# A change to a kernel

A Trainium2 kernel in raw Bass. Each change is traced through the code before it is run; then its result is given, and at the end why.

## The inputs

From the reference program:

~~~python
D_MODEL = 1024
BATCH = 1
SEQ = 256
DEPTH = 2
CHUNK = 64
N_MEM = 256
EPS = 1e-6
MASK_VALUE = -1e30
D_MIX = D_MODEL
HG_HEADS = 4
HG_DIM = D_MIX // 4 // HG_HEADS
D_A = HG_HEADS * HG_DIM
D_B = D_MIX // 4
CONV_W = 3
CONV_GROUPS = 4
D_C = D_MIX - D_A - D_B
MLA_HEADS = 8
MLA_V = D_C // MLA_HEADS
MLA_NOPE = 64
MLA_ROPE = 32
Q_LORA = D_MODEL // 4
KV_LORA = D_MODEL // 8
ROPE_THETA = 10000.0
Q_BLOCK = 128
SPLIT_SIZES = (D_A, D_A, D_A, D_A, D_B, D_B, D_B, Q_LORA, KV_LORA, MLA_ROPE)
D_IN = 4 * D_A + 3 * D_B + Q_LORA + KV_LORA + MLA_ROPE
XA_HEADS = 4
XA_DIM = D_MODEL // XA_HEADS
N_GROUPS = 4
EXPERTS_PER_GROUP = 8
N_EXPERTS = N_GROUPS * EXPERTS_PER_GROUP
TOP_K = 2
D_EXPERT = D_MODEL // 4
kernel_name = 'hybrid_chunk_causal_block'
~~~

The reference program's inputs, by name, type and shape:

~~~text
x: float32 [1, 256, 1024]
mem: float32 [1, 256, 1024]
positions: int32 [1, 256]
norm_mix: float32 [2, 1024]
w_in: float32 [2, 1024, 2208]
hgrn_lower_bounds: float32 [2, 256]
hgrn_norm: float32 [2, 64]
conv_w: float32 [2, 3, 256]
conv_norm: float32 [2, 256]
mla_q_norm: float32 [2, 256]
mla_w_uq: float32 [2, 256, 768]
mla_kv_norm: float32 [2, 128]
mla_w_ukv: float32 [2, 128, 1024]
mla_out_norm: float32 [2, 512]
w_out: float32 [2, 1024, 1024]
norm_cross: float32 [2, 1024]
norm_mem: float32 [2, 1024]
xa_wq: float32 [2, 1024, 1024]
xa_wk: float32 [2, 1024, 1024]
xa_wv: float32 [2, 1024, 1024]
xa_wo: float32 [2, 1024, 1024]
norm_ffn: float32 [2, 1024]
router_group_w: float32 [2, 1024, 4]
router_group_b: float32 [2, 4]
router_expert_w: float32 [2, 4, 1024, 8]
router_expert_b: float32 [2, 4, 8]
expert_w_gate: float32 [2, 32, 1024, 256]
expert_w_up: float32 [2, 32, 1024, 256]
expert_w_down: float32 [2, 32, 256, 1024]
final_norm: float32 [1024]
~~~

## The kernel

This version passes the check below. Parts that the changes do not touch are left out, as marked.

~~~python
from contextlib import ExitStack
import numpy as np
import concourse.bass as bass
from concourse import mybir
# ... lines 5 to 10 stand in the diff
P = 128
L = 2
S = 256
D = 1024
# ... lines 15 to 20 stand in the diff
MH, NOPE, ROPE, MV = 8, 64, 32, 64
QK = NOPE + ROPE
QROWS = NOPE + 2 * ROPE
KV_COLS = 128 + 2 * ROPE
# ... lines 25 to 30 stand in the diff
RING = 6
UNIT = 4096
LEVELS = 5
UNIT_DMAS = 1
# ... lines 35 to 51 left out
def unit_width(n):
    name, w, n0, n1, rows = UNITS[n]
    chunks = {"uq": 2, "ukv": 1}.get(name, KC)
    return chunks * (n1 - n0)
UNIT_AT = [0]
# ... lines 57 to 59 left out
UNITS_PER_QUAD = 6
STEP_UNITS = QUADS_PER_STEP * UNITS_PER_QUAD
DRAIN = 6
# ... lines 63 to 66 left out
MOE_STEPS = NE // QUAD // QUADS_PER_STEP
# ... lines 68 to 83 left out
    for at, unit in enumerate(units_in_use_order(lay)):
# ... lines 85 to 104 left out
    return next(n for n, use in enumerate(EARLY_USES) if use[:2] == (lay, k))
# ... lines 106 to 117 left out
RING_ORDER, LATER_ROUNDS_AT = [(0, name) for name in FIRST_KEYS_VALUES + OTHERS], []
# ... lines 119 to 124 left out
RING_AT = {unit: n for n, unit in enumerate(RING_ORDER)}
HALVED_BEHIND = ("xout1", 0)
def halved(n):
    before = RING_ORDER[n - RING][1] if RING <= n < len(RING_ORDER) else None
# ... lines 129 to 135 stand in the diff
TABLE_W = _at
PARAMS = {}
_at = 0
for _name, _w in [("gains", 4 * KC), ("g_hgrn", 1), ("g_conv", 2), ("g_lat", 3), ("g_out", 4), ("w_conv", 6), ("lb_raw", 2)]:
    PARAMS[_name] = (_at, _w)
# ... lines 141 to 146 stand in the diff
    def put(name, value):
        a, w = TABLES[name]
        t[:, a:a + w] = value
# ... lines 150 to 158 stand in the diff
    freq = np.float32(10000.0) ** (-np.arange(half, dtype=np.float32) * np.float32(2.0) / np.float32(ROPE))
    put("invfreq", freq[i % half][:, None])
    sine = i // ROPE % 2 == 1
    put("sinsign", np.where(sine & (i % ROPE < half), -1.0, 1.0)[:, None])
    put("quarter", np.where(sine, 0.0, 0.25)[:, None])
# ... lines 164 to 173 left out
LAYER_JOBS = [("mix_xt0", "V", 0), ("mix_xt1", "V", 1), ("mix_xt2", "V", 2), ("mix_xt3", "V", 0),
# ... lines 175 to 180 left out
              ("ms0", "V", 1), ("ms1", "V", 2), ("ms2", "V", 3), ("ms3", "V", 4), ("ms4", "V", 5), ("ms5", "V", 6),
              ("mt0", "A", 3), ("mt1", "A", 4), ("mt2", "A", 5), ("mt3", "A", 6), ("mt4", "A", 3), ("mt5", "A", 4),
              ("mo0", "A", 5), ("mo1", "A", 6), ("mss0", "A", 4), ("mss1", "A", 5), ("xv3", "A", 3),
              ("out0", "V", 7), ("out1", "V", 0), ("out2", "V", 1), ("cross_xt0", "V", 5), ("cross_xt1", "V", 6), ("out3", "V", 2),
              ("xq0", "A", 3), ("xq1", "A", 4), ("cross_xt2", "V", 7), ("cross_xt3", "V", 0), ("xs0", "A", 5), ("xs1", "A", 6),
# ... lines 186 to 192 stand in the diff
JOBS = [(0, *job) for job in KEY_VALUE_JOBS + LAYER_JOBS[4:]]
JOBS += [(0, *job) for job in PLACES]
JOBS += [(1, name, "A", 3) for name in NEXT_IN_QUAD.values()]
JOBS += [(1, *job) for job in MIX_INPUTS[:3] + [("xv2", "A", 3)] + MIX_INPUTS[3:] + LAYER_JOBS[4:] + PLACES]
INDEX = {(lay, name): n for n, (lay, name, _, _) in enumerate(JOBS)}
def emptied(lay, name):
    n = INDEX[lay, name]
    return sum(who == JOBS[n][2] for _, _, who, _ in JOBS[:n + 1])
def last_in_bank(n):
    return max((m for m in range(n) if JOBS[m][3] == JOBS[n][3]), default=None)
def hybrid_trunk(nc, tables, level_masks, a, out):
    with ExitStack() as ctx:
        def sb(name, shape, dt=F32, stack=ctx):
            return stack.enter_context(nc.sbuf_tensor(name, shape, dt))
# ... lines 207 to 222 left out
        w_rout = sb("w_rout", [P, KC, NG + NE])
        b_rout = sb("b_rout", [P, NG + NE])
        ropeT = sb("ropeT", [P, 2, S])
        def pm(lay, name):
            x, w = PARAMS[name]
            return ptab[:, lay, x:x + w]
# ... lines 229 to 235 stand in the diff
        nt = sb("nt", [P, 2])
        minus_half = sb("minus_half", [P, 2])
        mem_rs = sb("mem_rs", [P, 2])
        rounds_f = sb("rounds_f", [P, 1])
        rounds_i = sb("rounds_i", [P, 1], I32)
        def tb(name):
            x, w = TABLES[name]
            return tab[:, x:x + w]
# ... lines 244 to 277 left out
        with ExitStack() as st:
# ... lines 279 to 281 left out
            fT = pT.rearrange("p t h s -> p (t h s)").rearrange("p (c s) -> p c s", c=KC)
            xsm = sb("xsm", [P, 64], F32, st)
        with ExitStack() as st:
            sb("early_rest_experts", [P, EARLY_REST], F32, st)
            hn = sb("hn", [P, T, KC, P], F32, st)
            xT = sb("xT", [P, KC, P], F32, st)
            yy = sb("yy", [P, D], F32, st)
            sel = sb("sel", [P, T, QUAD, SLOTS], F32, st)
            comb = sb("comb", [P, T, QUAD, SLOTS], F32, st)
# ... lines 291 to 297 stand in the diff
            later_place = sb("later_place", [P, T, NE], F32, st)
        behind_mixer = TABLES["blk64"][0]
        last_gain = [ropeT.rearrange("p a s -> p (a s)"), tab[:, behind_mixer:behind_mixer + D // 2]]
# ... lines 301 to 312 stand in the diff
        pe_job, act_emptied, dve_emptied = sem("pe_job"), sem("act_emptied"), sem("dve_emptied")
        of_experts = ["rounds", "sel_written", "comb_written", "m_gather", "m_up", "m_turn", "m_down", "m_scatter",
                      "xt_ready", "silu", "hid_ready", "turned", "ya_ready", "yv_ready"]
        EXPERTS = [{n: sem(f"{n}{lay}") for n in of_experts} for lay in range(L)]
        LATER_ROUNDS = [{n: sem(f"later_{n}{lay}") for n in of_experts[1:] + ["places_moved"]} for lay in range(L)]
# ... lines 318 to 360 left out
        def _(sp):
# ... lines 362 to 375 left out
            def static_unit(base, n):
                lay, name = RING_ORDER[n]
                slot = n % RING
                of, before = RING_ORDER[n - RING] if n >= RING else (lay, None)
# ... lines 380 to 431 left out
            first = fixed_units[0, UNIT_AT[0]:UNIT_AT[1]].rearrange("(p h x) -> p h x", p=P, h=2)
            for n in range(2):
                half = slice(n * KC // 2 * S, (n + 1) * KC // 2 * S)
# ... lines 435 to 469 left out
        def _(pe):
# ... lines 471 to 473 left out
            ident = tb("ident")
            def wait_emptied(of, name):
                who = JOBS[INDEX[of, name]][2]
                pe.wait_ge(act_emptied if who == "A" else dve_emptied, emptied(of, name))
            def begin(name, of=None):
                of = lay if of is None else of
                n = INDEX[of, name]
                m = last_in_bank(n)
                if m is not None:
                    wait_emptied(JOBS[m][0], JOBS[m][1])
                return bank[JOBS[n][3]]
            def opened(name):
                return bank[JOBS[INDEX[lay, name]][3]]
            def after(name):
                wait_emptied(lay, name)
# ... lines 489 to 568 left out
            def free_unit(name, of=None):
                pe.wait_ge(pe_job, INDEX[lay if of is None else of, name] + 1)
                pe.sem_inc(unit_free, 1)
# ... lines 572 to 579 left out
            def freed(buffer):
                return unit_free if buffer is None else early_free
            def gather(E, q):
                pe.wait_ge(E["sel_written"], q + 1)
                for half in range(2):
                    for c in range(4):
                        for t in range(T):
# ... lines 587 to 601 stand in the diff
                        for e in range(QUAD):
                            mm = pe.matmul(bank[2][32 * e:32 * e + 32, :], xT[:, 2 * n + c, 32 * e:32 * e + 32],
                                           w[:, e, :, c], start=(n == 0 and c == 0), stop=(n == 3 and c == 1), tile_position=(0, 32 * e))
                        if first and n == 0 and c == 0:
                            mm.then_inc(half_free, 1)
                        if n == 0 and c == 0 and free_before is not None:
                            pe.wait_ge(E["m_down"], q * 2)
                            pe.sem_inc(free_before, 1)
                    if n == 3:
                        mm.then_inc(E["m_up"], 1)
                    else:
                        mm.then_inc(freed(buffer), 1)
            def turn(E, q, odd, free_up, behind_job=None):
# ... lines 615 to 617 left out
                pe.sem_inc(free_up, 1)
# ... lines 619 to 625 left out
            def down(E, q, base, units, behind_job=None, next_gathered=False, halves=(0, 1)):
                pe.wait_ge(E["turned"], q + 1)
                for n in halves:
                    number, buffer, loads = units[n]
                    if next_gathered:
                        pe.wait_ge(E["xt_ready"], (q + 1) * 2 + (n + 1))
# ... lines 632 to 657 left out
            def keep_busy(into, n):
                for _ in range(n):
                    pe.matmul(bank[into][:, 0:P], ident, tb("before"), start=True, stop=True)
# ... lines 661 to 692 left out
            for lay in range(L):
# ... lines 694 to 939 left out
                def raw_transposes(t, n):
                    wait_emptied(lay, f"xout{2 * t + n}")
                    o = begin(f"ffn_xt{2 * t + n}")
                    for c in range(4):
                        mm = pe.transpose(o[:, c * P:c * P + P], h[:, t, (4 * n + c) * P:(4 * n + c + 1) * P], ident)
                    mm.then_inc(pe_job, 1)
                def router(o, t, n):
                    after(f"ffn_xt{2 * t + n}")
# ... lines 948 to 953 stand in the diff
                to_rows("xout", oT, base, 1, 1, range(3))
                pe.wait_ge(M["params"], in_layer(lay, "params", 32))
                o = begin("router0")
                router(o, 0, 0)
                router(o, 0, 1).then_inc(pe_job, 1)
                raw_transposes(1, 0)
# ... lines 960 to 976 stand in the diff
                pe.matmul(o[:, 0:NE], tb("before"), chosen[:, 1], start=False, stop=True).then_inc(pe_job, 1)
# ... lines 978 to 985 stand in the diff
                def later_rounds(S, r):
                    with pe.If(r > 1):
                        with pe.Fori(MOE_STEPS, r * MOE_STEPS) as step:
                            base_j = pe.snap(ring_base)
                            pe.reg_add(ring_base, ring_base, LOADED * STEP_UNITS // RING)
                            for g in range(QUADS_PER_STEP):
                                q = step * QUADS_PER_STEP + (g - QUADS)
                                at = LATER_ROUNDS_AT[lay] + g * UNITS_PER_QUAD
# ... lines 994 to 996 left out
                                down(S, q, base_j, [(at + n, None, 0) for n in range(4, 6)])
                                pe.wait_ge(S["m_down"], q * 2 + 2)
                                pe.sem_inc(unit_free, 1)
# ... lines 1000 to 1006 stand in the diff
                        pe.matmul(o[:, 0:NE], tb("ones"), chosen[:, 1], start=False, stop=True).then_inc(pe_job, 1)
                    if q == 1:
                        pe.wait_ge(h_moved, 2 * T * (lay + 1))
                    if q and q != DRAIN:
# ... lines 1011 to 1024 left out
                    if q + 1 == DRAIN:
# ... lines 1026 to 1028 left out
                        pe.sem_inc(freed(units_of(q, 5, 6)[0][1]), 1)
# ... lines 1030 to 1062 left out
                pe.sem_inc(freed(units_of(q, 5, 6)[0][1]), 1)
        @block.scalar
        def _(act):
# ... lines 1066 to 1068 left out
                return 1
            def settle():
                act.wait_ge(M["act_step"], steps[0])
            def job(name, of=None):
# ... lines 1073 to 1078 stand in the diff
                        act.wait_ge(dve_emptied, emptied(lay, f"{ready}{2 * t + n}"))
                    half = slice(n * D // 2, (n + 1) * D // 2)
                    act.activation(junk[:, half], src[:, t, half], ACT.Square, scale=D ** -0.5,
                                   accum_out=ss[:, 2 * t + n:2 * t + n + 1]).then_inc(M["sumsq"], 1)
            def sum_squares_by_halves(junk, of=None):
                for n in range(2):
                    half = slice(n * D // 2, (n + 1) * D // 2)
                    for t in range(T):
                        if of is not None:
                            act.wait_ge(EXPERTS[of]["m_scatter"], 4 * (QUADS - 1) + (2 * n + t + 1))
                        act.activation(junk[:, t, half], h[:, t, half] if of is None else sums(t, n)[:, :], ACT.Square, scale=D ** -0.5,
                                       accum_out=ss[:, 2 * t + n:2 * t + n + 1]).then_inc(M["sumsq"], 1)
            def first_rstd(k, t):
                act.wait_ge(M["meansq"], in_layer(lay, "meansq", k + t + 1))
                act.activation(nt[:, t:t + 1], ms[:, t:t + 1], ACT.Ln).then_inc(M["act_step"], tick())
                settle()
# ... lines 1095 to 1101 stand in the diff
            def copy_out(name, dst, src=None, of=None):
                o = job(name, of)
                act.activation(dst, o[:, :] if src is None else src(o), ACT.Copy).then_inc(act_emptied, 1)
            def keep_memory(of, name):
# ... lines 1106 to 1110 left out
                else:
                    o = job(name, 0)
                    for t in range(T):
                        act.activation(vv[:, t, S * n:S * n + S], o[:, t * S:(t + 1) * S], ACT.Copy,
                                       scale=mem_rs[:, t:t + 1]).then_inc(M["act_step"], tick())
                    settle()
                    act.sem_inc(act_emptied, 1)
            def group_rstd(name, dst, n, done):
                o = job(name)
                act.activation(dst, o[:, :], ACT.Ln, bias=tb("eps"), scale=1.0 / n).then_inc(act_emptied, 1)
                act.wait_ge(act_emptied, emptied(lay, name))
                act.activation(dst, dst, ACT.Exp, scale=-0.5).then_inc(done, 1)
# ... lines 1123 to 1125 left out
            act.dma_start(ptab[:, :, :], a["params"][:, :, :]).then_inc(params_in, 16)
            load_tables(LN_EXP_TABLES)
            act.wait_ge(lb_x, 1)
            act.activation(lb_tmp[:, 0:L], lb_tmp[:, 0:L], ACT.Exp).then_inc(lb_x, 1)
            mrow = kT.rearrange("p c s -> p (c s)").rearrange("p (t d) -> p t d", t=T)
            act.wait_ge(mem_in, 16)
            act.dma_start(mkT[:, 1].bitcast(I32), a["positions"].broadcast_to([P, S])).then_inc(positions_in, 16)
# ... lines 1133 to 1141 left out
            for lay in range(L):
# ... lines 1143 to 1215 left out
                for t, mp in enumerate((mp0, mp1)):
                    act.wait_ge(M["mla_neg"], in_layer(lay, "mla_neg", t + 1))
                    for k in range(MH):
                        x = 8 * t + k
                        act.activation(mp[:, k], mp[:, k], ACT.Exp, bias=small[:, x:x + 1],
                                       accum_out=small[:, 16 + x:17 + x]).then_inc(M["mla_exp"], 1)
# ... lines 1222 to 1233 left out
                if lay == L - 1:
                    for n in range(2):
                        row = a["final_norm"].rearrange("(l d) -> l d", l=2)[n:n + 1]
                        act.dma_start(last_gain[n], row.broadcast_to([P, D // 2])).then_inc(last_gain_in, 16)
# ... lines 1238 to 1243 left out
                def exponentials(t):
                    for n in range(2 * t, 2 * t + 2):
                        act.wait_ge(M["x_max"], in_layer(lay, "x_max", n + 1))
                        o = job(f"xs{n}")
                        for k in range(2):
                            x = 2 * n + k
                            i = act.activation(pr[:, n // 2, 2 * (n % 2) + k], o[:, k * S:(k + 1) * S], ACT.Exp, bias=xsm[:, x:x + 1],
                                               scale=XD ** -0.5, accum_out=xsm[:, 8 + x:9 + x])
                            i.then_inc(M["x_exp"], 1)
                        act.wait_ge(M["x_exp"], in_layer(lay, "x_exp", 2 * n + 2))
                        act.sem_inc(act_emptied, 1)
# ... lines 1255 to 1261 left out
                exponentials(1)
                keep_turned(1)
                def start_sums(t, n):
                    act.wait_ge(dve_emptied, emptied(lay, f"xout{2 * t + n}"))
# ... lines 1266 to 1284 stand in the diff
                    act.activation(hid[:, :], bank[2][:, 0:FE], ACT.Silu).then_inc(E["silu"], 1)
                def keep_turns(E, q, odd):
                    act.wait_ge(E["m_turn"], q + 1)
                    act.activation(turned[:, 2 * odd:2 * odd + 4].rearrange("p c s -> p (c s)"), bank[2][:, :], ACT.Copy).then_inc(E["turned"], 1)
                def first_outputs(E, q):
                    act.wait_ge(E["m_down"], q * 2 + 1)
                    act.activation(yy[:, 0:512], bank[0][:, :], ACT.Copy).then_inc(E["ya_ready"], 1)
                def second_outputs(E, q):
                    act.wait_ge(E["m_down"], q * 2 + 2)
                    act.activation(yy[:, 512:1024], bank[1][:, :], ACT.Copy).then_inc(E["yv_ready"], 1)
# ... lines 1295 to 1327 left out
        def _(dve):
# ... lines 1329 to 1332 left out
            def settle():
                dve.wait_ge(M["dve_step"], steps[0])
            def st(i):
                i.then_inc(M["dve_step"], tick())
            def job(name):
                n = INDEX[lay, name]
                dve.wait_ge(pe_job, n + 1)
                return bank[JOBS[n][3]]
            def gone(i):
                i.then_inc(dve_emptied, 1)
# ... lines 1343 to 1345 left out
                dve.tensor_scalar(ms[:, t:t + 1], ss[:, 2 * t:2 * t + 1], ss[:, 2 * t + 1:2 * t + 2], EPS, ALU.add, ALU.add).then_inc(M["meansq"], 1)
                dve.wait_ge(M["meansq"], in_layer(lay, "meansq", k + t + 1))
                st(dve.tensor_scalar(minus_half[:, t:t + 1], ms[:, t:t + 1], -0.5, None, ALU.mult))
            def refine(k, t):
                col = slice(t, t + 1)
# ... lines 1351 to 1360 left out
            def keep_transposes(prefix, gain, t, halves=(0, 1)):
                for n in halves:
                    o = job(f"{prefix}_xt{2 * t + n}")
                    gone(dve.tensor_tensor((fT if prefix == "ffn" else uT)[:, 4 * n:4 * n + 4, t * P:t * P + P], o[:, :].rearrange("p (c s) -> p c s", c=4),
                                           gains[:, gain, 4 * n:4 * n + 4].unsqueeze(2).broadcast_to([P, 4, P]), ALU.mult))
            def add_bank(prefix, t, n):
                hx = h[:, t, 512 * n:512 * n + 512]
                gone(dve.tensor_tensor(hx, hx, job(f"{prefix}{2 * t + n}")[:, :], ALU.add))
# ... lines 1369 to 1421 left out
                    dve.tensor_scalar(mV[:, 0, n * S + t * P:n * S + (t + 1) * P], tb("ident"), column[:, t:t + 1], None, ALU.mult).then_inc(done, 1)
# ... lines 1423 to 1433 left out
            for lay in range(L):
# ... lines 1435 to 1625 left out
                        gone(dve.tensor_scalar(dst[:, :, keys - 64:keys], o[:, :, keys - 64:keys], QK ** -0.5, tb("chunkmask"), ALU.mult, ALU.add))
# ... lines 1627 to 1645 left out
                if lay == 0:
                    next_gain = ptab[:, 1, PARAMS["gains"][0] + 2 * KC:PARAMS["gains"][0] + 3 * KC]
                    dve.tensor_tensor(memN[:, :, :], memN[:, :, :], next_gain.unsqueeze(2).broadcast_to([P, KC, S]), ALU.mult).then_inc(next_gained, 1)
# ... lines 1649 to 1654 left out
                def probabilities(t):
# ... lines 1656 to 1658 left out
                    dve.tensor_tensor(pr[:, t], pr[:, t], xsm[:, 16 + 4 * t:20 + 4 * t].unsqueeze(2).broadcast_to([P, XH, S]), ALU.mult).then_inc(M["x_p"], 1)
# ... lines 1660 to 1672 left out
                dve.sem_inc(M["ffn_rstd"], 1)
                add_bank("xout", 1, 0)
                keep_transposes("ffn", 3, 0)
                dve.wait_ge(M["params"], in_layer(lay, "params", 32))
                def seg(x, *shape):
# ... lines 1678 to 1749 stand in the diff
                    dve.tensor_tensor(comb[:, :], sel[:, :], combine[:, :, e].unsqueeze(3).broadcast_to([P, T, QUAD, SLOTS]),
                                      ALU.mult).then_inc(E["comb_written"], 1)
                def experts(q):
                    return slice(q * QUAD, (q + 1) * QUAD)
                def keep_inputs(E, q):
                    for half in range(2):
# ... lines 1756 to 1761 stand in the diff
                def second_outputs(E, q):
# ... lines 1763 to 1774 stand in the diff
                st(dve.tensor_scalar(both, gap, 1.0, None, ALU.add))
                settle()
                st(dve.tensor_tensor(product, sum_g, both, ALU.mult))
                settle()
# ... lines 1779 to 1788 left out
                dve.wait_ge(M["first_slots"], in_layer(lay, "first_slots", 1))
                weighted_slots(E, 0, experts(0))
                def later_rounds(S):
                    r = dve.value_load(rounds_i[0:1, 0:1], min_val=1, max_val=8)
                    with dve.If(r > 1):
                        dve.tensor_copy(later_place[:, :, :], place[:, :, :]).then_inc(S["places_moved"], 1)
                        with dve.Fori(MOE_STEPS, r * MOE_STEPS) as step:
                            dve.reg_mod(half_at, step, MOE_STEPS)
                            first = dve.snap(half_at, min_val=0, max_val=MOE_STEPS - 1) * ne
                            of_step = bass.ds(first, ne)
                            dve.wait_ge(S["places_moved"], step - (MOE_STEPS - 1))
                            dve.tensor_scalar(later_place[:, :, of_step], later_place[:, :, of_step], float(SLOTS), None, ALU.subtract).then_inc(S["places_moved"], 1)
# ... lines 1801 to 1811 left out
                def count_rounds():
                    over = later_place[:, 0, 0:8]
                    gone(dve.tensor_reduce(rounds_f[:, :], job("totals")[:, 0:NE], AX.X, ALU.max))
                    dve.wait_ge(dve_emptied, emptied(lay, "totals"))
                    st(dve.tensor_tensor(over, rounds_f[:, 0:1].broadcast_to([P, 8]), tb("thresholds"), ALU.is_gt))
# ... lines 1817 to 1822 left out
                    dve.sem_inc(sp_rounds, 1)
                for q in range(QUADS):
# ... lines 1825 to 1836 left out
                    if q + 1 == DRAIN:
# ... lines 1838 to 1841 left out
                        dve.wait_ge(E["comb_written"], DRAIN + 1)
                        slot_matrix(E, DRAIN + 1, place, experts(DRAIN + 1))
            dve.wait_ge(last_gain_in, 32)
            for t in range(T):
# ... lines 1846 to 1852 stand in the diff
            dve.wait_ge(M["rstd0"], in_layer(L, "rstd0", 1))
            for t in range(T):
                col = slice(t, t + 1)
                st(dve.tensor_scalar(nt[:, col], rs0[:, col], rs0[:, col], minus_half[:, col], ALU.mult, ALU.mult))
# ... lines 1857 to 1859 left out
            dve.sem_inc(last_rstd, 1)
            for t in range(T):
                dve.scalar_tensor_tensor(result[:, t, D // 2:D], sums(t, 1)[:, :], rs[:, t:t + 1], last_gain[1], ALU.mult, ALU.mult).then_inc(second_scaled, 1)
        @block.gpsimd
        def _(pool):
# ... lines 1865 to 1870 left out
            done = [0]
            def step(i):
                done[0] += 1
                i.then_inc(rope_step, 1)
                pool.wait_ge(rope_step, done[0])
            reduced_angles(pool, step, mkT[:, 2], mkT[:, 1].bitcast(I32), mkT[:, 3], mkT[:, 4], mkT[:, 5],
                           tb("invfreq"), tb("quarter"), tb("halfpi"))
            pool.sem_inc(angles, 1)
            pool.wait_ge(rotary, 1)
            pool.tensor_scalar(ropeT[0:64, 1], mkT[0:64, 2], tb("sinsign")[0:64], None, ALU.mult).then_inc(rotary_ready, 1)
            pool.wait_ge(rotary_ready, 3)
            pool.tensor_scalar(ropeT[64:128, 0], mkT[64:128, 2], tb("sinsign")[64:128], None, ALU.mult).then_inc(rotary_ready, 1)
# ... lines 1883 to 1897 left out
def pack_params(a):
    def chunks(x, n):
# ... lines 1900 to 1906 left out
    return np.concatenate(parts, axis=2)
# ... lines 1908 to 1911 left out
def pack_fixed_units(a):
    half = ROPE // 2
# ... lines 1914 to 1971 left out
~~~

## The check

Each version is built for the chip and then run in the instruction-level simulator with its race detector on. The run must end, and the outputs must be finite and agree with the reference within bounds. A version can fail by a data race, a semaphore race, a deadlock, NaN or inf, wrong values, a read of memory that it has not written, or a refusal by the build. The simulator fills memory that was never written with NaN and refuses most reads of bytes that still belong to an earlier tile.

## Change 1, to the kernel above

~~~diff
--- before.py
+++ after.py
@@ -5,6 +5,7 @@
 F32 = mybir.dt.float32
 I32 = mybir.dt.int32
 U8 = mybir.dt.uint8
+U32 = mybir.dt.uint32
 ALU = mybir.AluOpType
 ACT = mybir.ActivationFunctionType
 AX = mybir.AxisListType
@@ -15,6 +16,7 @@
 T = S // P
 KC = D // P
 CHUNK = 64
+FIRST_GATHER = ((0, 0), (0, 1), (1, 0), (1, 1), (1, 2), (1, 3), (0, 2), (0, 3))
 EPS = 1e-6
 DIN = 2208
 HD = 64
@@ -25,6 +27,7 @@
 XH, XD = 4, 256
 NG, EG = 4, 8
 NE = NG * EG
+TOP = 2
 FE = 256
 SLOTS = 32
 QUAD = 4
@@ -129,7 +132,7 @@
     return HALVED_BEHIND.index(before) if before in HALVED_BEHIND else None
 TABLES = {}
 _at = 0
-for _name, _w in [("ident", P), ("ones", P), ("before", P), ("low_numbers", NE), ("thresholds", 8), ("chunkmask", 1), ("invfreq", 1),
+for _name, _w in [("ident", P), ("ones", P), ("before", P), ("numbers", NE), ("slots", SLOTS), ("thresholds", 8), ("chunkmask", 1), ("invfreq", 1),
                   ("sinsign", 1), ("quarter", 1), ("halfpi", 1), ("eps", 1), ("blk64", P), ("pe_sum", P), ("restart", S)]:
     TABLES[_name] = (_at, _w)
     _at += _w
@@ -141,6 +144,8 @@
     _at += _w
 PARAM_W = _at
 LN_EXP_TABLES, SILU_TABLES = 6, 18
+CHOSEN = 2.0 ** 20
+PADS = 4
 def shape_tables():
     t = np.zeros((P, TABLE_W), np.float32)
     i = np.arange(P)
@@ -150,9 +155,10 @@
     put("ident", np.eye(P))
     put("ones", 1.0)
     put("blk64", (i[:, None] // 64 == i[None] // 64))
-    put("before", i[:, None] < i[None])
+    put("before", (i[:, None] < i[None]) - CHOSEN * np.eye(P))
     put("restart", (np.arange(S) % CHUNK != 0)[None])
-    put("low_numbers", np.arange(NE)[None] - NE)
+    put("numbers", np.arange(NE)[None])
+    put("slots", np.arange(SLOTS)[None] - CHOSEN)
     put("thresholds", SLOTS * np.arange(8)[None])
     put("chunkmask", np.where(i < CHUNK, -1e30, 0.0)[:, None])
     half = ROPE // 2
@@ -186,7 +192,7 @@
               ("xq2", "A", 1), ("xq3", "A", 2), ("xt0", "A", 3), ("xt1", "A", 4), ("xs2", "A", 7), ("xs3", "A", 0),
               ("xo0", "V", 5), ("xo1", "V", 6), ("xout0", "V", 1), ("xt2", "A", 2), ("xt3", "A", 3), ("xo2", "V", 4), ("xo3", "V", 5),
               ("xout1", "V", 6), ("xout2", "V", 7), ("ffn_xt0", "V", 0), ("ffn_xt1", "V", 1), ("router0", "V", 3), ("ffn_xt2", "V", 0),
-              ("xout3", "V", 2), ("places0", "V", 1), ("ffn_xt3", "V", 2), ("router1", "V", 3)]
+              ("xout3", "V", 2), ("ffn_xt3", "V", 0), ("places0", "V", 1), ("router1", "V", 3)]
 PLACES = [("places1", "V", 3), ("totals", "V", 3)]
 KEY_VALUE_JOBS = [(name, "V" if name[1] == "k" else "A", n) for n, name in enumerate(FIRST_KEYS_VALUES)]
 MIX_INPUTS = LAYER_JOBS[:4]
@@ -229,7 +235,7 @@
         lb_raw = ptab[:, :, PARAMS["lb_raw"][0]:PARAM_W]
         lb_tab = sb("lb_tab", [P, 2, L, 2])
         lb_tmp = sb("lb_tmp", [P, 4, 2])
-        ss = sb("ss", [P, 4])
+        ss = sb("ss", [P, 5])
         ms = sb("ms", [P, 2])
         rs0 = sb("rs0", [P, 2])
         rs = sb("rs", [P, 2])
@@ -291,7 +297,7 @@
             hid = sb("hid", [P, FE], F32, st)
             turned = states.rearrange("p a b s -> p (a b) s")
             rt = turned.rearrange("p c s -> p (c s)")
-            lg = rt[:, 0:T * (NG + NE)].rearrange("p (t n) -> p t n", t=T)
+            lg = rt[:, 0:T * (PADS + NG + NE)].rearrange("p (t n) -> p t n", t=T)
             combine = sb("combine", [P, T, NE], F32, st)
             chosen = sb("chosen", [P, T, NE], F32, st)
             place = sb("place", [P, T, NE], F32, st)
@@ -301,12 +307,13 @@
         bank = [ctx.enter_context(nc.psum_tensor(f"bank{n}", [P, 512], F32)) for n in range(8)]
         def sums(t, n):
             return bank[4 + 2 * t + n]
-        counts = {"params": 32, "act_step": 0, "dve_step": 0, "sumsq": 12, "meansq": 6, "rstd0": 6, "normed": 6, "sig_q": 1,
+        counts = {"params": 32, "act_step": 0, "dve_step": 0, "sumsq": 13, "meansq": 6, "rstd0": 6, "normed": 6, "sig_q": 1,
                   "sig_g": 1, "fgate": 1, "logf": 1, "diff": 5, "expdiff": 7, "levels_ready": 5, "qk_state": 1, "ktok_scaled": 1,
                   "state_ready": 1, "scores_done": 1, "o_sum": 1, "hg_sq": 1, "hg_rstd": 1, "conv_yb": 1, "conv_sq": 1,
                   "conv_rstd": 1, "lat_sq": 1, "lat_rstd": 1, "lat_ready": 1, "kp_turned": 1, "mixed": 3, "mla_k": 1, "mla_q": 1,
                   "mla_neg": 2, "mla_exp": 16, "mla_p": 2, "mla_osq": 2, "mla_rstd": 2, "x_max": 4, "x_exp": 8, "x_p": 2,
-                  "r_exp": 2, "r_exp_e": 2, "r_chosen": 2, "ffn_rstd": 2, "first_slots": 1}
+                  "r_exp": 2, "r_exp_e": 2, "r_chosen": 2, "ffn_rstd": 2, "first_slots": 1,
+                  "half_done": 2, "half_kept": 3}
         M = {n: sem(n) for n in counts}
         def in_layer(lay, name, n):
             return lay * counts[name] + n
@@ -587,15 +594,18 @@
                             mm = pe.matmul(bank[half][:, c * P:c * P + P], hn[:, t, half * 4 + c],
                                            sel[:, t].rearrange("p e s -> p (e s)"), start=(t == 0), stop=(t == T - 1))
                     mm.then_inc(E["m_gather"], 1)
-            def gather_tile(t, half):
-                for c in range(4):
-                    mm = pe.matmul(bank[half][:, c * P:c * P + P], hn[:, t, half * 4 + c], sel[:, t].rearrange("p e s -> p (e s)"),
-                                   start=(t == 0 and c == 0), stop=(t == T - 1), skip_group_check=(c > 0))
+            def gather_chunks(t, chunks):
+                for c in chunks:
+                    at, x = FIRST_GATHER[c]
+                    mm = pe.matmul(bank[at][:, x * P:x * P + P], hn[:, t, c], sel[:, t].rearrange("p e s -> p (e s)"),
+                                   start=(t == 0 and x == 0), stop=(t == T - 1), skip_group_check=(x > 0))
                 return mm
             def up(E, q, base, units, free_before, part=range(4), first=False):
                 for n in part:
                     number, buffer, loads = units[n]
-                    if n % 2 == 0:
+                    if first and n == 0:
+                        pe.wait_ge(M["half_kept"], in_layer(lay, "half_kept", 3))
+                    elif n % 2 == 0 or first:
                         pe.wait_ge(E["xt_ready"], q * 2 + (n // 2 + 1))
                     w = unit_memory(base, number, buffer, loads).rearrange("p (c w e f) -> p e w c f", e=QUAD, w=2, c=2)
                     for c in range(2):
@@ -948,6 +958,24 @@
                     for c in range(4 * n, 4 * n + 4):
                         mm = pe.matmul(o[:, 0:NG + NE], fT[:, c, t * P:t * P + P], w_rout[:, c], start=(c == 0), stop=(c == KC - 1))
                     return mm
+                def last_transposes():
+                    for half, o in enumerate((begin("ffn_xt3"), opened("xout3"))):
+                        if half == 0:
+                            pe.wait_ge(M["half_kept"], in_layer(lay, "half_kept", 1))
+                        else:
+                            wait_emptied(lay, "xout3")
+                        for c in (2 * half, 2 * half + 1):
+                            mm = pe.transpose(o[:, c % 2 * P:c % 2 * P + P], h[:, 1, (4 + c) * P:(5 + c) * P], ident)
+                        mm.then_inc(pe_job if half else M["half_done"], 1)
+                def last_of_router(o):
+                    for half in range(2):
+                        if half == 0:
+                            pe.wait_ge(M["half_kept"], in_layer(lay, "half_kept", 2))
+                        else:
+                            after("ffn_xt3")
+                        for c in (4 + 2 * half, 5 + 2 * half):
+                            mm = pe.matmul(o[:, 0:NG + NE], fT[:, c, P:2 * P], w_rout[:, c], start=False, stop=(c == KC - 1))
+                    mm.then_inc(pe_job, 1)
                 raw_transposes(0, 0)
                 raw_transposes(0, 1)
                 free_unit("xout2")
@@ -960,17 +988,16 @@
                 to_rows("xout", oT, base, 1, 1, range(3, KC))
                 r1 = begin("router1")
                 router(r1, 1, 0)
+                free_unit("xout3")
+                last_transposes()
                 pe.wait_ge(M["r_chosen"], in_layer(lay, "r_chosen", 1))
                 pe.matmul(begin("places0")[:, 0:NE], tb("before"), chosen[:, 0], start=True, stop=True).then_inc(pe_job, 1)
-                raw_transposes(1, 1)
-                free_unit("xout3")
-                keep_busy(0, 3)
-                router(r1, 1, 1).then_inc(pe_job, 1)
+                last_of_router(r1)
                 pe.wait_ge(M["normed"], in_layer(lay, "normed", 5))
                 pe.wait_ge(M["first_slots"], in_layer(lay, "first_slots", 1))
-                gather_tile(0, 0)
-                gather_tile(0, 1)
-                keep_busy(2, 8)
+                wait_emptied(lay, "places0")
+                gather_chunks(0, range(KC))
+                keep_busy(2, 3)
                 pe.wait_ge(M["r_chosen"], in_layer(lay, "r_chosen", 2))
                 o = begin("places1")
                 pe.matmul(o[:, 0:NE], tb("ones"), chosen[:, 0], start=True, stop=False)
@@ -978,8 +1005,8 @@
                 keep_busy(2, 3)
                 pe.wait_ge(M["normed"], in_layer(lay, "normed", 6))
                 pe.wait_ge(E["sel_written"], 1)
-                for half in range(2):
-                    gather_tile(1, half).then_inc(E["m_gather"], 1)
+                gather_chunks(1, range(0, 2)).then_inc(M["half_done"], 1)
+                gather_chunks(1, range(2, 4)).then_inc(E["m_gather"], 1)
                 def units_of(q, first, behind):
                     ks = [q * UNITS_PER_QUAD + n for n in range(first, behind)]
                     return [(RING_AT.get((lay, k)), early_buffer(lay, k), 0 if early_buffer(lay, k) is None else early_loads(lay, k)) for k in ks]
@@ -1000,7 +1027,13 @@
                                 for t in range(T):
                                     scatter(S, q, g % 2, t)
                 for q in range(QUADS - 1):
-                    up(E, q, base, units_of(q, 0, 4), freed(units_of(q - 1, 5, 6)[0][1]) if q and q != DRAIN else None, first=q == 0)
+                    if q == 0:
+                        up(E, q, base, units_of(q, 0, 4), None, (0,), True)
+                        pe.wait_ge(E["xt_ready"], 1)
+                        gather_chunks(1, range(4, KC)).then_inc(E["m_gather"], 1)
+                        up(E, q, base, units_of(q, 0, 4), None, (1, 2, 3), True)
+                    else:
+                        up(E, q, base, units_of(q, 0, 4), freed(units_of(q - 1, 5, 6)[0][1]) if q != DRAIN else None)
                     if q == 0:
                         o = begin("totals")
                         pe.matmul(o[:, 0:NE], tb("ones"), chosen[:, 0], start=True, stop=False)
@@ -1073,6 +1106,18 @@
                 n = INDEX[lay if of is None else of, name]
                 act.wait_ge(pe_job, n + 1)
                 return bank[JOBS[n][3]]
+            def last_sum_squares(junk):
+                act.wait_ge(dve_emptied, emptied(lay, "xout2"))
+                act.activation(junk[:, 0:D // 2], h[:, 1, 0:D // 2], ACT.Square, scale=D ** -0.5,
+                               accum_out=ss[:, 2:3]).then_inc(M["sumsq"], 1)
+                for half in range(2):
+                    if half == 0:
+                        act.wait_ge(M["half_kept"], in_layer(lay, "half_kept", 1))
+                    else:
+                        act.wait_ge(dve_emptied, emptied(lay, "xout3"))
+                    x = slice(D // 2 + half * S, D // 2 + (half + 1) * S)
+                    act.activation(junk[:, x], h[:, 1, x], ACT.Square, scale=D ** -0.5,
+                                   accum_out=ss[:, 4 - half:5 - half]).then_inc(M["sumsq"], 1)
             def sum_squares(src, junk, t, ready=None):
                 for n in range(2):
                     if ready:
@@ -1095,7 +1140,7 @@
                 act.activation(rs0[:, t:t + 1], nt[:, t:t + 1], ACT.Exp, scale=-0.5).then_inc(M["rstd0"], 1)
             def last_half_rstd():
                 act.wait_ge(M["meansq"], in_layer(lay, "meansq", 6))
-                act.wait_ge(M["sumsq"], in_layer(lay, "sumsq", 12))
+                act.wait_ge(M["sumsq"], in_layer(lay, "sumsq", 13))
                 act.activation(nt[:, 1:2], ss[:, 3:4], ACT.Ln, bias=ms[:, 1:2]).then_inc(M["act_step"], tick())
                 settle()
                 act.activation(rs0[:, 1:2], nt[:, 1:2], ACT.Exp, scale=-0.5).then_inc(M["rstd0"], 1)
@@ -1266,19 +1311,20 @@
                     act.wait_ge(dve_emptied, emptied(lay, ("xo2", "xo3", "xout1", "xout2")[2 * t + n]))
                     act.activation(sums(t, n)[:, :], h[:, t, 512 * n:512 * n + 512], ACT.Copy).then_inc(h_moved, 1)
                 for t in range(T):
-                    sum_squares(h, hn[:, t].rearrange("p c k -> p (c k)"), t, "xout")
                     if t == 0:
+                        sum_squares(h, hn[:, t].rearrange("p c k -> p (c k)"), t, "xout")
                         first_rstd(4, t)
                     else:
+                        last_sum_squares(hn[:, t].rearrange("p c k -> p (c k)"))
                         last_half_rstd()
                     for n in range(2):
                         start_sums(t, n)
                     act.wait_ge(M["ffn_rstd"], in_layer(lay, "ffn_rstd", t + 1))
                     act.activation(hn[:, t].rearrange("p c k -> p (c k)"), h[:, t], ACT.Copy, scale=rs[:, t:t + 1]).then_inc(M["normed"], 1)
                 act.wait_ge(M["r_exp"], in_layer(lay, "r_exp", 1))
-                act.activation(rt[:, 100:108], rt[:, 100:108], ACT.Exp).then_inc(M["r_exp_e"], 1)
+                act.activation(rt[:, 152:160], rt[:, 152:160], ACT.Exp).then_inc(M["r_exp_e"], 1)
                 act.wait_ge(M["r_exp"], in_layer(lay, "r_exp", 2))
-                act.activation(rt[:, 112:114], rt[:, 112:114], ACT.Exp).then_inc(M["r_exp_e"], 1)
+                act.activation(rt[:, 160:162], rt[:, 160:162], ACT.Exp).then_inc(M["r_exp_e"], 1)
                 load_tables(SILU_TABLES)
                 def gates(E, q):
                     act.wait_ge(E["m_up"], q + 1)
@@ -1678,72 +1724,79 @@
                     n = int(np.prod(shape))
                     v = rt[:, x:x + n]
                     return v if len(shape) == 1 else v.rearrange("p (a b) -> p a b", a=shape[0])
-                low_numbers = tb("low_numbers")
-                top_g, low, eq_g, penalty, exp_g = seg(80, T), seg(82, T), seg(84, T, NG), seg(92, T, NG), seg(100, T, NG)
-                top1, top2, gap = seg(108, T), seg(110, T), seg(112, T)
-                eq, own, oh1, oh2, rest = (seg(128 + 64 * k, T, NE) for k in range(5))
-                gl, outside = lg[:, :, 0:NG], own
+                largest_g, largest = seg(80, T, 8), seg(112, T, 8)
+                number_g, number = seg(96, T, 8).bitcast(U32), seg(128, T, 8).bitcast(U32)
+                penalty, exp_g, gap = seg(144, T, NG), seg(152, T, NG), seg(160, T)
+                own, oh = seg(192, T, NE), rt[:, 256:256 + T * TOP * NE].rearrange("p (t k e) -> p t k e", t=T, k=TOP)
+                oh1, oh2 = oh[:, :, 0], oh[:, :, 1]
+                padded, of_experts = lg[:, :, 0:PADS + NG], lg[:, :, PADS + NG:PADS + NG + NE]
+                gl, top_g, top1, top2 = lg[:, :, PADS:PADS + NG], largest_g[:, :, 0:1], largest[:, :, 0], largest[:, :, 1]
+                st(dve.memset(lg[:, :, 0:PADS], -3e38))
+                settle()
                 def logits(t):
                     o = job(f"router{t}")
-                    gone(dve.scalar_tensor_tensor(lg[:, t], o[:, 0:NG + NE], rs[:, t:t + 1], b_rout[:, :], ALU.mult, ALU.add))
+                    gone(dve.scalar_tensor_tensor(lg[:, t, PADS:], o[:, 0:NG + NE], rs[:, t:t + 1], b_rout[:, :], ALU.mult, ALU.add))
                     dve.wait_ge(dve_emptied, emptied(lay, f"router{t}"))
-                def first_largest(x, top, t, n, equal):
-                    col = slice(t, t + 1)
-                    st(dve.tensor_reduce(top[:, col], x[:, t], AX.X, ALU.max))
+                def first_largest(top, at, x, t):
+                    st(dve.max(top[:, t], x[:, t]))
                     settle()
-                    st(dve.scalar_tensor_tensor(equal[:, t], x[:, t], top[:, col], low_numbers[:, 0:n], ALU.is_equal, ALU.mult))
-                    settle()
-                    st(dve.tensor_reduce(low[:, col], equal[:, t], AX.X, ALU.min))
+                    st(dve.max_index(at[:, t], top[:, t], x[:, t]))
                     settle()
                 def choose(t):
-                    col = slice(t, t + 1)
-                    first_largest(gl, top_g, t, NG, eq_g)
-                    st(dve.tensor_scalar(penalty[:, t], low_numbers[:, 0:NG], low[:, col], -1e30, ALU.not_equal, ALU.mult))
+                    first_largest(largest_g, number_g, padded, t)
+                    st(dve.tensor_scalar(penalty[:, t], tb("numbers")[:, PADS:PADS + NG], number_g[:, t, 0:1], -1e30, ALU.not_equal, ALU.mult))
                     settle()
-                    st(dve.tensor_tensor(own[:, t].rearrange("p (g e) -> p g e", g=NG), lg[:, t, NG:].rearrange("p (g e) -> p g e", g=NG),
+                    st(dve.tensor_tensor(own[:, t].rearrange("p (g e) -> p g e", g=NG), of_experts[:, t].rearrange("p (g e) -> p g e", g=NG),
                                          penalty[:, t].unsqueeze(2).broadcast_to([P, NG, EG]), ALU.add))
                     settle()
-                    first_largest(own, top1, t, NE, eq)
-                    st(dve.tensor_scalar(oh1[:, t], low_numbers, low[:, col], None, ALU.is_equal))
+                    first_largest(largest, number, own, t)
+                    st(dve.tensor_tensor(oh[:, t], tb("numbers").unsqueeze(1).broadcast_to([P, TOP, NE]),
+                                         number[:, t, 0:TOP].unsqueeze(2).broadcast_to([P, TOP, NE]), ALU.is_equal))
                     settle()
-                    st(dve.scalar_tensor_tensor(rest[:, t], oh1[:, t], -1e30, own[:, t], ALU.mult, ALU.add))
-                    settle()
-                    first_largest(rest, top2, t, NE, eq)
-                    st(dve.tensor_scalar(oh2[:, t], low_numbers, low[:, col], None, ALU.is_equal))
-                    settle()
-                    st(dve.tensor_tensor(chosen[:, t], oh1[:, t], oh2[:, t], ALU.add))
-                    settle()
-                    dve.sem_inc(M["r_chosen"], 1)
-                    st(dve.tensor_scalar(outside[:, t], chosen[:, t], 1e6, -1e6 - SLOTS, ALU.mult, ALU.add))
-                    settle()
-                def put_places(t):
+                    dve.tensor_tensor(chosen[:, t], oh1[:, t], oh2[:, t], ALU.add).then_inc(M["r_chosen"], 1)
+                def first_slots(t, written):
                     o = job(f"places{t}")
-                    gone(dve.tensor_tensor(place[:, t], o[:, 0:NE], outside[:, t], ALU.add))
-                    dve.wait_ge(dve_emptied, emptied(lay, f"places{t}"))
-                def first_slots(t, written):
-                    dve.tensor_tensor(sel[:, t], place[:, t, 0:QUAD].unsqueeze(2).broadcast_to([P, QUAD, SLOTS]),
-                                      tb("low_numbers")[:, NE - SLOTS:NE].unsqueeze(1).broadcast_to([P, QUAD, SLOTS]), ALU.is_equal).then_inc(written, 1)
+                    dve.tensor_tensor(sel[:, t], o[:, 0:QUAD].unsqueeze(2).broadcast_to([P, QUAD, SLOTS]),
+                                      tb("slots").unsqueeze(1).broadcast_to([P, QUAD, SLOTS]), ALU.is_equal).then_inc(written, 1)
+                def keep_places(t):
+                    gone(dve.tensor_copy(place[:, t], job(f"places{t}")[:, 0:NE]))
+                def add_last_bank():
+                    o = job("xout3")
+                    for half in range(2):
+                        x = slice(D // 2 + half * S, D // 2 + (half + 1) * S)
+                        dve.tensor_tensor(h[:, 1, x], h[:, 1, x], o[:, half * S:(half + 1) * S], ALU.add).then_inc(dve_emptied if half else M["half_kept"], 1)
+                def keep_last_transposes():
+                    for half, of in enumerate(("ffn_xt3", "xout3")):
+                        if half == 0:
+                            dve.wait_ge(M["half_done"], in_layer(lay, "half_done", 1))
+                        else:
+                            job("ffn_xt3")
+                        c = slice(4 + 2 * half, 6 + 2 * half)
+                        dve.tensor_tensor(fT[:, c, P:2 * P], bank[JOBS[INDEX[lay, of]][3]][:, 0:S].rearrange("p (c s) -> p c s", c=2),
+                                          gains[:, 3, c].unsqueeze(2).broadcast_to([P, 2, P]), ALU.mult).then_inc(dve_emptied if half else M["half_kept"], 1)
                 logits(0)
                 keep_transposes("ffn", 3, 1, (0,))
                 choose(0)
                 dve.wait_ge(M["sumsq"], in_layer(lay, "sumsq", 11))
-                dve.tensor_scalar(ms[:, 1:2], ss[:, 2:3], EPS, None, ALU.add).then_inc(M["meansq"], 1)
-                add_bank("xout", 1, 1)
-                put_places(0)
-                first_slots(0, M["first_slots"])
-                keep_transposes("ffn", 3, 1, (1,))
+                st(dve.tensor_scalar(minus_half[:, 1:2], ss[:, 2:3], EPS, None, ALU.add))
+                add_last_bank()
+                settle()
+                dve.wait_ge(M["sumsq"], in_layer(lay, "sumsq", 12))
+                dve.tensor_tensor(ms[:, 1:2], minus_half[:, 1:2], ss[:, 4:5], ALU.add).then_inc(M["meansq"], 1)
+                keep_last_transposes()
                 dve.wait_ge(M["meansq"], in_layer(lay, "meansq", 6))
-                dve.wait_ge(M["sumsq"], in_layer(lay, "sumsq", 12))
+                dve.wait_ge(M["sumsq"], in_layer(lay, "sumsq", 13))
                 st(dve.tensor_scalar(minus_half[:, 1:2], ss[:, 3:4], ms[:, 1:2], -0.5, ALU.add, ALU.mult))
                 refine(4, 1)
                 dve.sem_inc(M["ffn_rstd"], 1)
+                first_slots(0, M["first_slots"])
+                keep_places(0)
                 logits(1)
                 choose(1)
-                put_places(1)
                 ne = QUADS_PER_STEP * QUAD
                 def slot_matrix(E, q, places, e):
                     dve.tensor_tensor(sel[:, :], places[:, :, e].unsqueeze(3).broadcast_to([P, T, QUAD, SLOTS]),
-                                      tb("low_numbers")[:, NE - SLOTS:NE].unsqueeze(1).unsqueeze(1).broadcast_to([P, T, QUAD, SLOTS]),
+                                      tb("slots").unsqueeze(1).unsqueeze(1).broadcast_to([P, T, QUAD, SLOTS]),
                                       ALU.is_equal).then_inc(E["sel_written"], 1)
                 def weighted_slots(E, q, e):
                     dve.wait_ge(E["sel_written"], q + 1)
@@ -1756,6 +1809,19 @@
                         dve.wait_ge(E["m_gather"], q * 2 + (half + 1))
                         dve.tensor_tensor(xT[:, 4 * half:4 * half + 4], bank[half][:, :].rearrange("p (c s) -> p c s", c=4),
                                           gains[:, 3, 4 * half:4 * half + 4].unsqueeze(2).broadcast_to([P, 4, P]), ALU.mult).then_inc(E["xt_ready"], 1)
+                def keep_first_inputs():
+                    for done, count, c0, kept in ((M["half_done"], in_layer(lay, "half_done", 2), 0, M["half_kept"]), (E["m_gather"], 1, 2, E["xt_ready"]),
+                                                  (E["m_gather"], 2, 4, M["dve_step"]), (E["m_gather"], 2, 6, E["xt_ready"])):
+                        dve.wait_ge(done, count)
+                        at, x = FIRST_GATHER[c0]
+                        c = slice(c0, c0 + 2)
+                        i = dve.tensor_tensor(xT[:, c], bank[at][:, x * P:x * P + S].rearrange("p (c s) -> p c s", c=2),
+                                              gains[:, 3, c].unsqueeze(2).broadcast_to([P, 2, P]), ALU.mult)
+                        if c0 == 4:
+                            st(i)
+                            settle()
+                        else:
+                            i.then_inc(kept, 1)
                 def hidden(E, q):
                     dve.wait_ge(E["silu"], q + 1)
                     dve.tensor_tensor(hid[:, :], hid[:, :], bank[2][:, FE:2 * FE], ALU.mult).then_inc(E["hid_ready"], 1)
@@ -1763,12 +1829,13 @@
                     dve.wait_ge(E["m_down"], q * 2 + 2)
                     dve.tensor_copy(yy[:, 512:1024], bank[1][:, :]).then_inc(E["yv_ready"], 1)
                 first_slots(1, E["sel_written"])
-                st(dve.tensor_tensor(exp_g, gl, top_g.unsqueeze(2).broadcast_to([P, T, NG]), ALU.subtract))
+                st(dve.tensor_tensor(exp_g, gl, top_g.broadcast_to([P, T, NG]), ALU.subtract))
                 st(dve.tensor_tensor(gap, top2, top1, ALU.subtract))
                 settle()
                 dve.sem_inc(M["r_exp"], 2)
-                keep_inputs(E, 0)
-                sum_g, both, product, w1, w2 = seg(114, T), seg(116, T), seg(118, T), seg(120, T), seg(122, T)
+                keep_first_inputs()
+                keep_places(1)
+                sum_g, both, product, w1, w2 = seg(164, T), seg(166, T), seg(168, T), seg(170, T), seg(172, T)
                 dve.wait_ge(M["r_exp_e"], in_layer(lay, "r_exp_e", 1))
                 st(dve.tensor_reduce(sum_g, exp_g, AX.X, ALU.add))
                 dve.wait_ge(M["r_exp_e"], in_layer(lay, "r_exp_e", 2))
@@ -1846,7 +1913,7 @@
                 dve.wait_ge(M["sumsq"], in_layer(L, "sumsq", t + 1))
                 st(dve.tensor_tensor(result[:, t, 0:D // 2], sums(t, 0)[:, :], last_gain[0], ALU.mult))
             dve.wait_ge(M["sumsq"], in_layer(L, "sumsq", 2 * T))
-            dve.scalar_tensor_tensor(ms[:, :], ss[:, 0::2], EPS, ss[:, 1::2], ALU.add, ALU.add).then_inc(M["meansq"], 1)
+            dve.scalar_tensor_tensor(ms[:, :], ss[:, 0:4:2], EPS, ss[:, 1:4:2], ALU.add, ALU.add).then_inc(M["meansq"], 1)
             dve.wait_ge(M["meansq"], in_layer(L, "meansq", 1))
             st(dve.tensor_scalar(minus_half[:, :], ms[:, :], -0.5, None, ALU.mult))
             settle()
~~~

### Trace

1. The diff, in order.
   - U32, FIRST_GATHER and TOP are added.
   - Table `low_numbers` becomes `numbers` plus `slots`; `before` gains a diagonal of -2^20.
   - Job order becomes xout3, ffn_xt3 (bank 0), places0, router1.
   - `ss` grows to 5 columns, and `lg` gets 4 pad columns per tile.
   - `sumsq` becomes 13 per layer; `half_done` 2 and `half_kept` 3 are new.
   - PE: gather by chunks, split last transposes and router, and an `up` split at q 0.
   - ACT: `last_sum_squares`, and Exp on rt 152:160 and 160:162.
   - DVE: `max`/`max_index` routing, halves of the xout3 add and of ffn_xt3, slots read straight from PSUM, `keep_first_inputs`.

2. Tables. `tab` grows by 32 columns (128 bytes) and `ss` by 4 bytes; the total cannot be formed. `last_gain[1]` starts at blk64 and takes 512 columns; blk64+pe_sum+restart = 128+128+256 = 512, so it still fits.

3. Place values. `before.T @ chosen` gives count(i<j) - 2^20·chosen[j]. The slot table is s - 2^20. Equality needs a chosen token with count s; an unchosen one has a value of at least 0 in the first round. Later rounds subtract 32 at a time: count 40 gives 8 - 2^20, slot 8. All are integers below 2^24, so exact. `totals` uses `ones`, unaffected. `keep_busy` multiplies the new `before` into a bank that later restarts.

4. Job order. PE increments `pe_job` at router0, ffn_xt2, xout3, ffn_xt3 (second half only), places0, router1, places1, totals: list order. DVE increments `dve_emptied` at router0, ffn_xt2, xout3 second half, ffn_xt3 second half, `keep_places(0)`, router1, `keep_places(1)`, totals. Same order.

5. Are split halves covered? `half_kept`: xout3 first half 1, ffn_xt3 first half 2, first xT chunks 3. `half_done`: transposes 1, gather chunks 2. Each has one incrementing engine and layer 1 starts from 3 and 2. PE reads h columns 512:768 after `half_kept` 1 and 768:1024 after xout3 is emptied. The router reads fT 4,5 after `half_kept` 2 and fT 6,7 after ffn_xt3. ACT reads the same h halves behind the same two waits, and its `start_sums(1,1)` and hn copy follow them.

6. Banks in that stretch. DVE reads the second half of bank 2 while PE transposes into bank 0; PE enters bank 2 only after xout3 is emptied. DVE reads bank 0 while PE writes bank 2. `last_of_router` waits for both reads, so gather into bank 0 and `keep_busy(2,3)` follow. `wait_emptied(lay, "places0")` guards bank 1 before chunk 2 writes it.

7. Gather bits. Tile 0: chunk 0 starts bank 0 and chunk 2 starts bank 1; the others at x>0 have start False and find the bits clear, which overwrites, as the Trainium skill's PSUM page has for groups at disjoint columns. In order: c0,c1 bank 0; c2..c5 bank 1; c6,c7 bank 0. No second start falls in either bank. Tile 1 accumulates everywhere.

8. Reads during the gather. DVE reads bank 0 columns 0:256 after `half_done` 2, while PE writes chunks 2,3 in bank 1. `m_gather` 1 then opens bank 1. PE resumes at chunks 4..7 only after `xt_ready` 1, which DVE raises after bank 1 is read; `half_kept` 3, awaited by `up` n=0, closes the bank 0 read. DVE reads the rest at `m_gather` 2. No overlap.

9. `up` at q 0. n=0 reads xT 0,1 behind `half_kept` 3. n=1 reads 2,3 behind `xt_ready` 1. n=2,3 wait for `xt_ready` 2; xT 4,5 completed before it through `st` and `settle()`. Part (0,) then (1,2,3) issues `half_free` once, `m_up` once. Bank 2 stays open across the gather, which uses other banks.

10. Sum of squares. ACT puts 512:768 in ss[4] at 12 and 768:1024 in ss[3] at 13. DVE forms ss[2]+EPS in `minus_half`, settles, adds ss[4] after 12 into `ms`, then uses ss[3] after 13. `last_half_rstd` waits for `meansq` 6 and 13. The final norm takes 0:4:2 and 1:4:2, two columns each. Overwriting `minus_half` follows the wait on `meansq` 6, by which its reader ended.

11. Deadlock? DVE's add needs xout3 and sumsq 11; ACT's 11 needs xout2 emptied, earlier. `places0` sits behind `last_transposes`, whose waits DVE meets before it asks for places0. ACT's `normed` 6 needs `ffn_rstd` 2, raised before `first_slots(0)`. `keep_places(1)` precedes totals and waits only for places1. No cycle.

12. Routing layout: lg 0:80, largest_g 80:96, number_g 96:112, largest 112:128, number 128:144, penalty 144:152, exp_g 152:160, gap 160:162, sums 164:174, own 192:256, oh 256:384. These are disjoint, match the Exp ranges, and end below the old 448. The pad memset settles before `max`, and runs after DVE has waited for xout2.

13. Values. Padded x has 8 elements, groups at indices 4..7, compared with numbers 4..7. In `own`, other groups sit near -1e30, so ranks 0 and 1 are in the group. One `max` replaces the masking. The uint32 index as pointer scalar is legal: the Trainium skill's scalar-operand page has [P,1] scalars converted on load from any 4-byte dtype. In the `tensor_tensor` a uint32 input becomes fp32 too, exact for 0..31. One PSUM input at most per DVE instruction.

14. `chosen` is now raised directly by `r_chosen`; PE waits for it. `oh` was settled before the sum.

15. `place[:, 1]` is the thinnest item: the old code waited for `dve_emptied` straight after the write; `keep_places(1)` does not. The reader for q 1 is in omitted lines. `settle()` calls after the `sum_g` reduction wait for later DVE instructions; the Trainium skill calls VectorE's queue strict FIFO, though whether the detector credits this is not shown. `place[:, 0]` is covered by the router1 wait in `logits(1)`.

16. Omitted lines could still name `low_numbers`, `eq` or `rest`; nothing printed does. `of_experts` inside the DVE function shadows a list used only outside it in printed lines.

17. Weighing: values, banks, counts and order all close. The riskiest new access is bank 1 shared by places0 and the gather, closed by `wait_emptied(lay, "places0")`; the residual is the q 1 read of `place[:, 1]`, followed by refusal of a mixed-dtype operand. The forecast is a pass.

Verdict before the run: it passes the check (chance of passing: 77 in 100).

### Result

The version passed the check. It also gave the right result on a Trainium2 chip.

## Why change 1 passed

A near version failed with a data race:

~~~text
PsumBankConflict: PSUM bank conflict (core 0): DVE READ(bank0) and the earlier PE WRITE(bank0) both use PSUM bank 0, partitions 0-31, and nothing orders them: the earlier instruction is PE instruction #732 and engine DVE is only synchronized with PE instructions through #730.
Prior Instruction I-1592 :  PE Matmult out=[dt.float32@bank0_set+384:[[512, 128], [1, 128]]] in=[dt.float32@tab_set:[[974, 128], [1, 128]], dt.float32@early4_set+1920:[[4096, 128], [1, 128]]] start_tensor_calc=True stop_tensor_calc=True is_transpose=True tile_size=(128, 128) tile_position=(0, 0)  update:S[pe_job]++1
[cut]
~~~

From that version to this one (the hunks that bear on the fault; 6 others are left out):

~~~diff
--- before.py
+++ after.py
@@ -960,6 +960,5 @@
                     return mm
                 def last_transposes():
-                    o = begin("ffn_xt3")
-                    for half in range(2):
+                    for half, o in enumerate((begin("ffn_xt3"), opened("xout3"))):
                         if half == 0:
                             pe.wait_ge(M["half_kept"], in_layer(lay, "half_kept", 1))
@@ -967,5 +966,5 @@
                             wait_emptied(lay, "xout3")
                         for c in (2 * half, 2 * half + 1):
-                            mm = pe.transpose(o[:, c * P:c * P + P], h[:, 1, (4 + c) * P:(5 + c) * P], ident)
+                            mm = pe.transpose(o[:, c % 2 * P:c % 2 * P + P], h[:, 1, (4 + c) * P:(5 + c) * P], ident)
                         mm.then_inc(pe_job if half else M["half_done"], 1)
                 def last_of_router(o):
@@ -1767,5 +1767,5 @@
                         dve.tensor_tensor(h[:, 1, x], h[:, 1, x], o[:, half * S:(half + 1) * S], ALU.add).then_inc(dve_emptied if half else M["half_kept"], 1)
                 def keep_last_transposes():
-                    for half in range(2):
+                    for half, of in enumerate(("ffn_xt3", "xout3")):
                         if half == 0:
                             dve.wait_ge(M["half_done"], in_layer(lay, "half_done", 1))
@@ -1773,5 +1773,5 @@
                             job("ffn_xt3")
                         c = slice(4 + 2 * half, 6 + 2 * half)
-                        dve.tensor_tensor(fT[:, c, P:2 * P], bank[JOBS[INDEX[lay, "ffn_xt3"]][3]][:, half * S:(half + 1) * S].rearrange("p (c s) -> p c s", c=2),
+                        dve.tensor_tensor(fT[:, c, P:2 * P], bank[JOBS[INDEX[lay, of]][3]][:, 0:S].rearrange("p (c s) -> p c s", c=2),
                                           gains[:, 3, c].unsqueeze(2).broadcast_to([P, 2, P]), ALU.mult).then_inc(dve_emptied if half else M["half_kept"], 1)
                 logits(0)
~~~

The easiest break was a PSUM bank that DVE reads in halves while PE still writes it. In the near version both transpose halves went into the bank of `begin("ffn_xt3")`, bank 0. DVE read the first half after `half_done` 1, while PE went on to the second half.

The message fits. The prior instruction is a transpose to `bank0_set+384` that increments `pe_job`: chunk 3 of `c * P`, with source offset 1920 = 1024 + 7·128. DVE was synchronized only through PE #730, likely the `half_done` transpose. The DVE access is not printed, but it is likely the first read in `keep_last_transposes`. Different columns do not help: the Trainium skill's PSUM page says that two engines on one bank and quadrant collide at any address.

Here `enumerate((begin("ffn_xt3"), opened("xout3")))` sends half 1 to bank 2, and the reader follows with `enumerate(("ffn_xt3", "xout3"))`. `wait_emptied(lay, "xout3")` keeps PE off bank 2 until both halves of `add_last_bank` have been read. `last_of_router` then waits for both transpose reads before any gather.

The first gather keeps the same rule: chunks 0 and 1 are read in bank 0 while chunks 2 and 3 fill bank 1. The rest wait for `half_kept` 3 and `xt_ready` 1.

The trace in hindsight. The forecast was right. Steps 6 and 8 decided it: they followed which bank each engine holds during the split transposes and the split gather, the first of which is where the near version failed.



Step 15 rested on left-out lines: the q 1 reader of `place[:, 1]`, and whether the detector credits DVE queue order. Steps 2 and 16 also left the space total and any hidden use of old names open. The pass shows for this version that no race was reported, that it fits, and that no old name breaks the build. It does not show whether the detector credits DVE queue order, since a wait in the left-out lines may order the q 1 read of `place[:, 1]`. It also settles the operand doubt of step 17, since the build accepted the mixed dtypes. The separate chip run gave the right result.

To carry over. When a PSUM result is handed over in halves, check that the engine still writing has moved to a different bank, or at least a different quadrant, from the half being read, and that a wait closes each bank before its next writer; disjoint columns of one bank and quadrant do not separate PE and DVE.
